# Second-product low weight halves in the feed-forward blocks: moved from VectorE subtraction to a ScalarE negated copy plus a Pool accumulate DMA

A Trainium2 kernel in raw Bass, reviewed for correctness before it was run.

## The reference

~~~python
import math
import jax, jax.numpy as jnp
from jax import lax
import numpy as np
D_MODEL = 1024
BATCH = 1
SEQ = 512
DEPTH = 2
N_MEM = 256
D_MIX = D_MODEL
D_DIFF = D_MIX // 2
N_DIFF_HEADS = 4
DIFF_V_DIM = D_DIFF // N_DIFF_HEADS
DIFF_QK_DIM = DIFF_V_DIM // 2
ROPE_DIM = DIFF_QK_DIM // 4
ROPE_THETA = 500000.0
D_GMLP = D_MIX - D_DIFF
N_GMLP_GROUPS = 4
GMLP_GROUP_DIM = D_GMLP // N_GMLP_GROUPS
CHUNK = 128
Q_BLOCK = 128
N_CROSS_HEADS = 4
CROSS_HEAD_DIM = D_MODEL // N_CROSS_HEADS
D_FF = ((8 * D_MODEL // 3 + 255) // 256) * 256
D_IN = 3 * D_DIFF + 2 * D_GMLP
NORM_EPS = 1e-6
NEG_INF = -1e30
kernel_name = 'hybrid_diffattn_gmlp_macaron'
def rms_norm(x, g):
    xf = x.astype(jnp.float32)
    y = xf * lax.rsqrt(jnp.mean(xf * xf, axis=-1, keepdims=True) + NORM_EPS)
    return (y * g.astype(jnp.float32)).astype(x.dtype)
def layer_norm(x, g, b):
    xf = x.astype(jnp.float32)
    mu = jnp.mean(xf, axis=-1, keepdims=True)
    xc = xf - mu
    y = xc * lax.rsqrt(jnp.mean(xc * xc, axis=-1, keepdims=True) + NORM_EPS)
    return (y * g.astype(jnp.float32) + b.astype(jnp.float32)).astype(x.dtype)
def swiglu(x, wgu, wd):
    gate, up = jnp.split(x @ wgu, 2, axis=-1)
    return (jax.nn.silu(gate) * up) @ wd
def rope_tables(positions):
    inv_freq = 1.0 / (ROPE_THETA ** (jnp.arange(0, ROPE_DIM, 2, dtype=jnp.float32) / ROPE_DIM))
    ang = positions.astype(jnp.float32)[..., None] * inv_freq
    return jnp.cos(ang), jnp.sin(ang)
def partial_rope(t, cos, sin):
    c = cos[:, :, None, None, :].astype(t.dtype)
    s = sin[:, :, None, None, :].astype(t.dtype)
    half = ROPE_DIM // 2
    t1 = t[..., :half]
    t2 = t[..., half:ROPE_DIM]
    return jnp.concatenate([t1 * c - t2 * s, t2 * c + t1 * s, t[..., ROPE_DIM:]], axis=-1)
def diff_attention(q, k, v, lam):
    b, s = q.shape[0], q.shape[1]
    nb = s // Q_BLOCK
    k1 = k[..., 0, :].transpose(0, 2, 1, 3)
    k2 = k[..., 1, :].transpose(0, 2, 1, 3)
    vh = v.transpose(0, 2, 1, 3)
    qb = (q * (DIFF_QK_DIM ** -0.5)).reshape(b, nb, Q_BLOCK, N_DIFF_HEADS, 2, DIFF_QK_DIM)
    qb = qb.transpose(1, 0, 3, 4, 2, 5)
    key_pos = jnp.arange(s)
    lam32 = lam.astype(jnp.float32)
    def one_block(args):
        qblk, start = args
        q_pos = start + jnp.arange(Q_BLOCK)
        causal = key_pos[None, :] <= q_pos[:, None]
        s1 = jnp.einsum('bhqd,bhkd->bhqk', qblk[:, :, 0], k1).astype(jnp.float32)
        s2 = jnp.einsum('bhqd,bhkd->bhqk', qblk[:, :, 1], k2).astype(jnp.float32)
        p1 = jax.nn.softmax(jnp.where(causal, s1, NEG_INF), axis=-1)
        p2 = jax.nn.softmax(jnp.where(causal, s2, NEG_INF), axis=-1)
        w = (p1 - lam32 * p2).astype(vh.dtype)
        return jnp.einsum('bhqk,bhkd->bhqd', w, vh)
    out = lax.map(one_block, (qb, jnp.arange(nb) * Q_BLOCK))
    return out.transpose(1, 0, 3, 2, 4).reshape(b, s, N_DIFF_HEADS, DIFF_V_DIM)
def chunked_spatial_gating(u, v, ws, bs, ln_g, ln_b):
    b, s = u.shape[0], u.shape[1]
    vn = layer_norm(v, ln_g, ln_b)
    vc = vn.reshape(b, s // CHUNK, CHUNK, N_GMLP_GROUPS, GMLP_GROUP_DIM)
    causal = jnp.tril(jnp.ones((CHUNK, CHUNK), dtype=bool))
    w = jnp.where(causal[None], ws, 0)
    mixed = jnp.einsum('gts,bnsgc->bntgc', w, vc) + bs.T[None, None, :, :, None]
    return (u * mixed.reshape(b, s, N_GMLP_GROUPS, GMLP_GROUP_DIM)).reshape(b, s, D_GMLP)
def cross_attention(hn, mem_n, wq, wkv, wo):
    b, s = hn.shape[0], hn.shape[1]
    m = mem_n.shape[1]
    q = (hn @ wq).reshape(b, s, N_CROSS_HEADS, CROSS_HEAD_DIM)
    kv = (mem_n @ wkv).reshape(b, m, 2, N_CROSS_HEADS, CROSS_HEAD_DIM)
    sc = jnp.einsum('bshd,bmhd->bhsm', q, kv[:, :, 0]).astype(jnp.float32) * (CROSS_HEAD_DIM ** -0.5)
    p = jax.nn.softmax(sc, axis=-1).astype(hn.dtype)
    o = jnp.einsum('bhsm,bmhd->bshd', p, kv[:, :, 1]).reshape(b, s, D_MODEL)
    return o @ wo
def setup_inputs(seed: int = 0) -> dict:
    key = jax.random.key(seed)
    ks = jax.random.split(key, 32)
    f32 = jnp.float32
    def nrm(k, shape, fan_in):
        return jax.random.normal(k, shape, f32) * (fan_in ** -0.5)
    def gain(k, shape):
        return 1.0 + 0.02 * jax.random.normal(k, shape, f32)
    L = DEPTH
    return {
        'x': jax.random.normal(ks[0], (BATCH, SEQ, D_MODEL), f32),
        'mem': jax.random.normal(ks[1], (BATCH, N_MEM, D_MODEL), f32),
        'positions': jnp.broadcast_to(jnp.arange(SEQ, dtype=jnp.int32)[None, :], (BATCH, SEQ)),
        'ffn1_norm': gain(ks[2], (L, D_MODEL)),
        'ffn1_wgu': nrm(ks[3], (L, D_MODEL, 2 * D_FF), D_MODEL),
        'ffn1_wd': nrm(ks[4], (L, D_FF, D_MODEL), D_FF),
        'mix_norm': gain(ks[5], (L, D_MODEL)),
        'w_in': nrm(ks[6], (L, D_MODEL, D_IN), D_MODEL),
        'lam_q1': 0.1 * jax.random.normal(ks[7], (L, DIFF_QK_DIM), f32),
        'lam_k1': 0.1 * jax.random.normal(ks[8], (L, DIFF_QK_DIM), f32),
        'lam_q2': 0.1 * jax.random.normal(ks[9], (L, DIFF_QK_DIM), f32),
        'lam_k2': 0.1 * jax.random.normal(ks[10], (L, DIFF_QK_DIM), f32),
        'subln': gain(ks[11], (L, DIFF_V_DIM)),
        'gmlp_ln_g': gain(ks[12], (L, N_GMLP_GROUPS, GMLP_GROUP_DIM)),
        'gmlp_ln_b': 0.02 * jax.random.normal(ks[13], (L, N_GMLP_GROUPS, GMLP_GROUP_DIM), f32),
        'gmlp_ws': nrm(ks[14], (L, N_GMLP_GROUPS, CHUNK, CHUNK), CHUNK),
        'gmlp_bs': gain(ks[15], (L, N_GMLP_GROUPS, CHUNK)),
        'w_out': nrm(ks[16], (L, D_MIX, D_MODEL), D_MIX),
        'cross_norm': gain(ks[17], (L, D_MODEL)),
        'mem_norm': gain(ks[18], (L, D_MODEL)),
        'cross_wq': nrm(ks[19], (L, D_MODEL, D_MODEL), D_MODEL),
        'cross_wkv': nrm(ks[20], (L, D_MODEL, 2 * D_MODEL), D_MODEL),
        'cross_wo': nrm(ks[21], (L, D_MODEL, D_MODEL), D_MODEL),
        'ffn2_norm': gain(ks[22], (L, D_MODEL)),
        'ffn2_wgu': nrm(ks[23], (L, D_MODEL, 2 * D_FF), D_MODEL),
        'ffn2_wd': nrm(ks[24], (L, D_FF, D_MODEL), D_FF),
        'final_norm': gain(ks[25], (D_MODEL,)),
    }
def reference(x, mem, positions, ffn1_norm, ffn1_wgu, ffn1_wd, mix_norm, w_in,
              lam_q1, lam_k1, lam_q2, lam_k2, subln, gmlp_ln_g, gmlp_ln_b, gmlp_ws,
              gmlp_bs, w_out, cross_norm, mem_norm, cross_wq, cross_wkv, cross_wo,
              ffn2_norm, ffn2_wgu, ffn2_wd, final_norm):
    b, s = x.shape[0], x.shape[1]
    cos, sin = rope_tables(positions)
    h = x
    for i in range(DEPTH):
        h = h + 0.5 * swiglu(rms_norm(h, ffn1_norm[i]), ffn1_wgu[i], ffn1_wd[i])
        hn = rms_norm(h, mix_norm[i])
        proj = hn @ w_in[i]
        q, k, v, gu, gv = jnp.split(
            proj, [D_DIFF, 2 * D_DIFF, 3 * D_DIFF, 3 * D_DIFF + D_GMLP], axis=-1)
        q = partial_rope(q.reshape(b, s, N_DIFF_HEADS, 2, DIFF_QK_DIM), cos, sin)
        k = partial_rope(k.reshape(b, s, N_DIFF_HEADS, 2, DIFF_QK_DIM), cos, sin)
        v = v.reshape(b, s, N_DIFF_HEADS, DIFF_V_DIM)
        lam_init = 0.8 - 0.6 * math.exp(-0.3 * i)
        lam = (jnp.exp(jnp.sum(lam_q1[i].astype(jnp.float32) * lam_k1[i].astype(jnp.float32)))
               - jnp.exp(jnp.sum(lam_q2[i].astype(jnp.float32) * lam_k2[i].astype(jnp.float32)))
               + lam_init)
        attn = diff_attention(q, k, v, lam)
        attn = (rms_norm(attn, subln[i]) * (1.0 - lam_init)).reshape(b, s, D_DIFF)
        gu = jax.nn.gelu(gu, approximate=False).reshape(b, s, N_GMLP_GROUPS, GMLP_GROUP_DIM)
        gv = jax.nn.gelu(gv, approximate=False).reshape(b, s, N_GMLP_GROUPS, GMLP_GROUP_DIM)
        gm = chunked_spatial_gating(gu, gv, gmlp_ws[i], gmlp_bs[i], gmlp_ln_g[i], gmlp_ln_b[i])
        h = h + jnp.concatenate([attn, gm], axis=-1) @ w_out[i]
        h = h + cross_attention(rms_norm(h, cross_norm[i]), rms_norm(mem, mem_norm[i]),
                                cross_wq[i], cross_wkv[i], cross_wo[i])
        h = h + 0.5 * swiglu(rms_norm(h, ffn2_norm[i]), ffn2_wgu[i], ffn2_wd[i])
    return rms_norm(h, final_norm)
_drawn_inputs = setup_inputs
def setup_inputs(seed=0):
    import zlib
    import numpy as np
    out = dict(_drawn_inputs(seed))
    spreads = {}
    factors = {'ffn1_norm': 4.313,
     'lam_q2': 5.189,
     'subln': 4.606,
     'gmlp_ln_g': 8.0,
     'gmlp_ln_b': 8.0,
     'gmlp_bs': 5.954,
     'cross_norm': 8.0,
     'mem_norm': 8.0,
     'ffn2_norm': 6.488,
     'final_norm': 2.816}
    for name, (base, spread) in spreads.items():
        noise = np.random.default_rng([zlib.crc32(name.encode()), seed]).standard_normal(out[name].shape)
        drawn = base * np.exp(spread * noise) if base else spread * noise
        out[name] = __import__('jax').numpy.asarray(drawn.astype(out[name].dtype))
    for name, factor in factors.items():
        out[name] = (out[name] * factor).astype(out[name].dtype)
    return out
~~~

## The kernel before

This version passed the check below.

Parts that the change does not touch are left out, as marked.

~~~python
import math
from contextlib import ExitStack
import numpy as np
import concourse.bass as bass
from concourse import mybir
P = 128
D = 1024
S = 512
M = 256
LAYERS = 2
FF = 2816
KT = D // P
ST = S // P
MT = M // P
HT = FF // P
HK = HT // 2
HEADS = 4
HALF = 8
EPS = 1e-6
QK_SCALE = 64.0 ** -0.5
CROSS_SCALE = 256.0 ** -0.5
NEG = -1e30
UP1 = 0
GV = UP1 + 20
QQ = GV + 2
KK = QQ + 2
GU = KK + 2
VV = GU + 2
CK = VV + 2
CV = CK + 4
WO = CV + 4
WQ = WO + 4
CO = WQ + 4
UP2 = CO + 4
UNITS = UP2 + 20
assert UNITS % 2 == 0
STAGES = 4
BULK = 168 * 128
G_FFN1, G_FINAL, G_MIX, G_CROSS, G_FFN2, G_MEM, G_SUBLN = 0, 16, 24, 40, 56, 72, 88
HS = S // 2
FAST = 18
WHOLE = HT - FAST
CHUNKS = 8
FFN_UNITS = 20
# ... lines 45 to 57 left out
FFN_ORDER = ffn_order()
FFN_AT = {name: n for n, name in enumerate(name for name in FFN_ORDER if name[0] != "S")}
# ... lines 60 to 74 left out
def macaron_kernel(nc, x, mem, positions, ffn1_norm, ffn1_wgu, ffn1_wd, mix_norm, w_in,
# ... lines 76 to 81 left out
    ALU = mybir.AluOpType
    ACT = mybir.ActivationFunctionType
    AX = mybir.AxisListType
    ds = bass.ds
    ctx = ExitStack()
    with ctx:
        def sem(name):
            return ctx.enter_context(nc.semaphore(name))
# ... lines 90 to 151 left out
        form_lo = sb("form_lo", [P, 2048], f32r, w_lo_at + 192)
        sraw = [sb("sraw0", [P, 2048], f32, w_hi_at + 8 * K1 + 256), sb("sraw1", [P, 2048], f32, w_lo_at + 8 * K1 + 256)]
        sums = sb("sums", [P, 4, S], f32, sumsq_at)
        G = sb("G", [P, 2, S], f32, aux_at)
        U = sb("U", [P, 2, S], f32, aux_at + 4 * K1)
# ... lines 157 to 166 left out
        Gn = sb("Gn", [P, S], f32, sh + 83 * K1)
        more_hi = sb("more_hi", [P, 2, 1536], f32r, sh + 64 * K1 + 64)
        more_lo = sb("more_lo", [P, 2, 1536], f32r, sh + 76 * K1 + 192)
        assert sh + 88 * K1 + 192 <= 229344, sh + 88 * K1
        gu = sb("gu", [P, HEADS, S], f32, sh)
# ... lines 172 to 215 left out
        FIN_BANK = (0, 2, 4, 6)
        STAT_BANK, STAT_COL = FIN_BANK[2] + 1, 3 * P
        ps = ctx.enter_context(nc.psum_tensor("ps", [P, 8, 512], f32))
# ... lines 219 to 261 left out
        s_loaded = [sem("s_loaded0"), sem("s_loaded1")]
        s_split = sem("s_split")
        first_rounded = sem("first_rounded")
        first_forms = sem("first_forms")
        second_rounded = sem("second_rounded")
        second_forms = sem("second_forms")
        first_product = sem("first_product")
        second_product = sem("second_product")
        g0_read = sem("g0_read")
        g0_scaled = sem("g0_scaled")
        b_copied = sem("b_copied")
        c_copied = sem("c_copied")
        u1_read = sem("u1_read")
        u0_read = sem("u0_read")
        x_read = sem("x_read")
        fast_silu = sem("fast_silu")
        fast_scaled = sem("fast_scaled")
        fast_prod = sem("fast_prod")
        n_gated = sem("n_gated")
        n_silu = sem("n_silu")
        n_scaled = sem("n_scaled")
        n_read = sem("n_read")
        n_done = sem("n_done")
        wn_rounded = sem("wn_rounded")
        wn_ready = sem("wn_ready")
        d_done = sem("d_done")
        d_read = sem("d_read")
        hid_rounded = sem("hid_rounded")
        hid_ready = sem("hid_ready")
        small_loaded = sem("small_loaded")
        ws_masked = sem("ws_masked")
        gelu_ready = sem("gelu_ready")
        var_ready = sem("var_ready")
        rstd_ready = sem("rstd_ready")
        vn_final = sem("vn_final")
        vn_rounded = sem("vn_rounded")
        vn_ready = sem("vn_ready")
        qk_copied = sem("qk_copied")
        qk_roped = sem("qk_roped")
        qk_turned = sem("qk_turned")
        qkT_rounded = sem("qkT_rounded")
# ... lines 303 to 353 left out
        CHAIN = ST * 4 + 2 * ST + ST + 16 * 3 + HEADS * 2 + 1 + 2 * HEADS
# ... lines 355 to 405 left out
        def _(sp):
# ... lines 407 to 427 left out
            def ffn_loads(L, up, wgu, wd):
                F = 2 * L + (up == UP2)
                for kind, i in FFN_ORDER:
                    if kind == "S":
                        if i < 2:
                            sp.wait_ge(w_used, used(L, up + 1))
                        else:
                            sp.wait_ge(s_split, fast_no(F, i - 2))
                        col = fast_tile(i) * P
                        for a, c in ((1024, col), (0, col + FF)):
                            sp.dma_start(sraw[i % 2][:, a:a + 1024].rearrange("p (k c) -> p k c", c=P),
                                         wgu[L, :, c:c + P].rearrange("(k p) c -> p k c", p=P)).then_inc(s_loaded[i % 2], 16)
                        continue
# ... lines 441 to 481 left out
        def _(pool):
            pool.memset(ident[:, :], 0.0).then_inc(setup_pool, 1)
            pool.memset(ones[:, :], 1.0).then_inc(setup_pool, 1)
            pool.memset(rb[:, 0:3 * P], 0.0).then_inc(setup_pool, 1)
            pool.memset(m_half[:, :], -0.5).then_inc(setup_pool, 1)
            pool.wait_ge(setup_pool, 4)
            pool.affine_select(out=ident[:, :], in_=ident[:, :], compare_op=ALU.not_equal, fill=1.0,
                               base=0, pattern=[[-1, P]], channel_multiplier=1).then_inc(setup_pool, 1)
            for n, shift in enumerate((0, -64, 64)):
                last = pool.affine_select(out=rb[:, n * P:(n + 1) * P], in_=rb[:, n * P:(n + 1) * P],
                                          compare_op=ALU.is_ge, fill=NEG, base=shift, pattern=[[-1, P]],
                                          channel_multiplier=1)
            last.then_inc(setup_pool, 1)
            def clear_sum(first_sum):
                pool.memset(sumsq[:, :], 0.0).then_inc(sum_ready, 1)
            def add_square(sq_no, before, m2):
                pool.wait_ge(sq_ready, sq_no)
                pool.wait_ge(sum_ready, before)
                pool.tensor_tensor(out=sumsq[:, :], in0=sumsq[:, :], in1=tmp[:, m2, :], op=ALU.add)\
                    .then_inc(sum_ready, 1)
            def inverse_rms(n):
                pool.wait_ge(ms_ready, n)
                pool.tensor_tensor(out=rtok[:, :], in0=msq[:, :], in1=m_half[:, 0:ST], op=ALU.pow)\
                    .then_inc(r_ready, 1)
            def stage_sums(L, stage, stats_before):
                if L * 4 + stats_before > 1:
                    pool.wait_ge(stat_done, L * 4 + stats_before - 1)
                if stage in (0, 3):
                    pool.wait_ge(second_forms, fast_no(2 * L + stage // 3, FAST - 1))
                clear_sum(0)
                for m in range(KT):
                    if (L, stage, m) != (LAYERS - 1, 3, KT - 1):
                        add_square(tile_no(L, stage, m) - KT, sum_no(L, stage, m) - 1, m % 2)
            for L in range(0, LAYERS):
                inverse_rms(L * 4 + 1)
                stage_sums(L, 0, 1)
                inverse_rms(L * 4 + 2)
                pool.wait_ge(small_loaded, L * 64 + 64)
                pool.affine_select(out=wsr[:, :, :], in_=wsr[:, :, :], compare_op=ALU.is_ge, fill=0.0,
                                   base=0, pattern=[[0, HEADS], [-1, P]], channel_multiplier=1)\
                    .then_inc(ws_masked, 1)
                pool.wait_ge(var_ready, L + 1)
                pool.tensor_tensor(out=rstd[:, :, :], in0=vareps[:, :, :],
                                   in1=m_half[:, :].rearrange("p (a b) -> p a b", b=HEADS), op=ALU.pow)\
                    .then_inc(rstd_ready, 1)
                pool.wait_ge(mem_ms_ready, L + 1)
                pool.tensor_tensor(out=mss[:, 2, :], in0=mss[:, 1, :], in1=m_half[:, 0:MT], op=ALU.pow)\
                    .then_inc(mem_r_ready, 1)
                for hd in range(HEADS):
                    pool.wait_ge(oms_ready, L * 4 + hd + 1)
                    pool.tensor_tensor(out=rh[:, :], in0=msh[:, :], in1=m_half[:, 0:ST], op=ALU.pow)\
                        .then_inc(rh_powered, 1)
                    pool.wait_ge(rh_powered, L * 4 + hd + 1)
                    pool.tensor_tensor(out=rh[:, :], in0=rh[:, :], in1=rs[:, hd, 0, :], op=ALU.mult)\
                        .then_inc(rh_ready, 1)
                stage_sums(L, 1, 2)
                inverse_rms(L * 4 + 3)
                stage_sums(L, 2, 3)
                inverse_rms(L * 4 + 4)
                stage_sums(L, 3, 4)
            inverse_rms(LAYERS * 4 + 1)
        @block.scalar
        def _(act):
            def load_gains(dst, src):
                act.dma_start(dst, src).then_inc(gains_loaded, 16)
            act.dma_start(rows[G_FFN1:G_FFN1 + LAYERS * KT, :], ffn1_norm.rearrange("l (t p) -> (l t) p", p=P))\
               .then_inc(ffn1_gain_loaded, 16)
            for col, g in ((G_MIX, mix_norm), (G_CROSS, cross_norm), (G_FFN2, ffn2_norm),
                           (G_MEM, mem_norm)):
                load_gains(rows[col:col + LAYERS * KT, :], g.rearrange("l (t p) -> (l t) p", p=P))
            load_gains(rows[G_FINAL:G_FINAL + KT, :], final_norm.rearrange("(t p) -> t p", p=P))
            load_gains(rows[G_SUBLN:G_SUBLN + LAYERS, :], subln)
            act.dma_start(pos_i[:, :], positions[0].rearrange("(t p) -> t p", p=P)).then_inc(pos_loaded, 16)
            for n, v in enumerate([lam_q1, lam_k1, lam_q2, lam_k2]):
                act.dma_start(lam_in[:, n, :], v.rearrange("l d -> (l d)").unsqueeze(0).to_broadcast([P, LAYERS * 64]))\
# ... lines 557 to 563 left out
            def round_tile(no, m, gcol):
                act.wait_ge(h_ready, no)
                act.activation(hn_hi[:, slice(m, m + 1), :], h[:, slice(m, m + 1), :], ACT.Copy,
                               scale=gains[:, slice(gcol, gcol + 1)]).then_inc(hn_rounded, 1)
            def square_tile(m, b, sum_before):
                if sum_before > 0:
# ... lines 570 to 630 left out
            def ffn(L, f, up, stage, rb_no, gain, next_gain, next_unit):
                F = 2 * L + f
# ... lines 633 to 638 left out
                def pair_scaled(k):
                    if k >= 2:
                        act.wait_ge(t_made, F * 12 + 3 * (k - 1))
                    for b in range(2):
                        last = act.activation(tb[:, k % 2, b, :], h[:, k + 4 * b, :], ACT.Copy,
                                              scale=gains[:, gain + k + 4 * b:gain + k + 4 * b + 1])
                    last.then_inc(t_scaled, 1)
                def pair_rounded(k):
# ... lines 647 to 666 left out
                def first_plain(q):
                    wait_sraw(q)
                    if q:
                        act.wait_ge(first_product, step_no(F, q - 1, 1))
                    else:
                        act.wait_ge(w_used, base + 5)
                    act.activation(form_hi[:, 0:1024], sraw[q % 2][:, 1024:2048], ACT.Copy).then_inc(first_rounded, 1)
                def first_sums(q):
                    if q:
                        act.wait_ge(first_product, step_no(F, q - 1, 3))
                    act.wait_ge(form_summed, 3 * (fast_no(F, q) - 1) + 2)
                    act.activation(form_hi[:, 1024:2048], sums[:, 2:4, :].rearrange("p a c -> p (a c)"), ACT.Copy)\
                       .then_inc(first_rounded, 1)
                def second_plain(q):
                    if q < 2:
                        act.wait_ge(n_done, F + 1)
                    else:
                        act.wait_ge(second_product, step_no(F, q - 2, 3))
                    act.activation(more_hi[:, q % 2, 1024:1536], sraw[q % 2][:, 512:1024], ACT.Copy).then_inc(second_rounded, 1)
                def second_sums(q):
                    act.wait_ge(form_summed, 3 * fast_no(F, q))
                    act.activation(more_hi[:, q % 2, 0:1024], sums[:, 0:2, :].rearrange("p a c -> p (a c)"), ACT.Copy)\
                       .then_inc(second_rounded, 1)
                def copy_y(q):
                    act.wait_ge(first_product, step_no(F, q, 1))
                    if q >= 2:
                        act.wait_ge(hid_ready, hid_no(F, fast_tile(q - 2)))
                    else:
                        act.wait_ge(t_ready, F * 4 + 4)
                    act.activation(G[:, q % 2, 0:HS], ps[:, pair(q) + 1, HS:S], ACT.Copy).then_inc(y_copied, 1)
                def copy_b(q):
                    act.wait_ge(first_product, step_no(F, q, 2))
                    if q >= 2:
                        act.wait_ge(fast_prod, fast_no(F, q - 2))
                    act.activation(U[:, q % 2, 0:HS], ps[:, pair(q), 0:HS], ACT.Copy).then_inc(b_copied, 1)
                def copy_c(q):
                    act.wait_ge(second_product, step_no(F, q, 1))
                    act.activation(U[:, q % 2, HS:S], ps[:, pair(q), 0:HS], ACT.Copy).then_inc(c_copied, 1)
# ... lines 705 to 757 left out
                first_sums(0)
                second_plain(0)
                whole_silu(3)
                second_sums(0)
                whole_hid(3)
                down_round(1, 0)
                down_round(1, 1)
                for n in range(FAST):
# ... lines 766 to 773 left out
                    if n == 0:
                        second_plain(1)
                        second_sums(1)
                    else:
                        copy_c(n - 1)
# ... lines 779 to 793 left out
                    if n and n + 1 < FAST:
                        second_plain(n + 1)
                        second_sums(n + 1)
                final = (L, f) == (LAYERS - 1, 1)
                fast_hid(FAST - 2)
# ... lines 799 to 801 left out
                act.wait_ge(second_product, step_no(F, FAST - 2, 3))
                act.activation(more_hi[:, 0, :], raw[:, u % 2, 0:1536], ACT.Copy).then_inc(w_rounded, FFN_UNITS - 3)
                fast_silu_(FAST - 1)
                down_round(CHUNKS - 1, 1)
                fast_hid(FAST - 1)
                def round_next(n):
                    u = next_unit + n
                    act.wait_ge(w_loaded[n], 32 * (L * (UNITS // 2) + u // 2 + 1))
                    if n:
                        act.wait_ge(s_split, fast_no(F, FAST - 1))
                    else:
                        act.wait_ge(first_product, step_no(F, FAST - 1, 3))
                    act.activation(w_hi[:, n, :], raw[:, n, :], ACT.Copy).then_inc(w_rounded, 1)
                act.wait_ge(second_forms, fast_no(F, FAST - 1))
                for m in range(KT):
                    if m == 2 and not final:
# ... lines 818 to 828 left out
            for L in range(0, LAYERS):
# ... lines 830 to 845 left out
                for t in range(ST):
                    act.activation(k_tok[:, t, :], ps[:, t, :], ACT.Gelu, scale=rtok[:, t:t + 1])\
                       .then_inc(gelu_ready, 1)
                for t in range(MT):
# ... lines 850 to 865 left out
                for t in range(ST):
                    act.activation(q_tok[:, t, :], ps[:, 4 + t, :], ACT.Copy, scale=rtok[:, t:t + 1])\
                       .then_inc(qk_copied, 1)
                round_unit(L, GU)
# ... lines 870 to 876 left out
                for t in range(ST):
                    act.activation(k_tok[:, t, :], ps[:, t, :], ACT.Copy, scale=rtok[:, t:t + 1])\
                       .then_inc(qk_copied, 1)
                def gelu_gu(half):
# ... lines 881 to 902 left out
                def round_mg(half):
                    act.wait_ge(mem_turned, L * 2 + half + 1)
                    for n in range(4):
                        m = 4 * half + n
                        act.activation(mg_hi[:, m, :], ps[:, 4 + n // 2, (n % 2) * M:(n % 2 + 1) * M], ACT.Copy,
                                       scale=gains[:, slice(L * KT + G_MEM + m, L * KT + G_MEM + m + 1)]).then_inc(mg_rounded, 1)
                round_gm(0)
                round_gm(1)
# ... lines 911 to 915 left out
                for t in range(ST):
                    if t < ST - 1:
                        act.wait_ge(v_done, L * 3 + t + 1)
                    else:
                        act.wait_ge(w_used, used(L, VV + 1))
                    act.activation(v_hi[:, t, :], ps[:, t, :], ACT.Copy, scale=rtok[:, t:t + 1])\
                       .then_inc(v_rounded, 1)
                round_unit(L, CK + 1)
# ... lines 924 to 934 left out
                def exponentials(s):
                    qb, b = s % 4, s % 2
                    N = (qb + 1) * P
# ... lines 938 to 1026 left out
            for t in (0, 2):
                for c in range(2):
                    act.activation(o_sb[:, t, c * 512:(c + 1) * 512], ps[:, FIN_BANK[t] + c, :],
                                   ACT.Copy, scale=rtok[:, t:t + 1]).then_inc(fin_ready, 1)
        @block.vector
        def _(dve):
# ... lines 1033 to 1048 left out
            def add_tile(products, m, bank, factor):
                dve.wait_ge(w_used, products)
                dve.scalar_tensor_tensor(out=h[:, slice(m, m + 1), :], in0=ps[:, bank:bank + 1, :], scalar=factor,
                                         in1=h[:, slice(m, m + 1), :], op0=ALU.mult, op1=ALU.add).then_inc(h_ready, 1)
            def low_tile(no, m, gcol):
                dve.wait_ge(hn_rounded, no)
# ... lines 1055 to 1058 left out
            def mean_square(n, bank, col=0):
                dve.wait_ge(stat_done, n - 1)
                dve.tensor_scalar(msq[:, :], ps[:, bank, col:col + ST], 1.0 / D, EPS, ALU.mult, ALU.add)\
                   .then_inc(ms_ready, 1)
            done = [0]
# ... lines 1064 to 1101 left out
            dve.wait_ge(x_squared, ST)
            dve.tensor_scalar(msq[:, :], xsq[:, :], 1.0 / D, EPS, ALU.mult, ALU.add).then_inc(ms_ready, 1)
            dve.wait_ge(setup_pe, 3)
            setup(dve.tensor_copy(pos_t[:, :], ps[:, 7, LAYERS * KT:LAYERS * KT + ST]))
            dve.wait_ge(lam_loaded, 16 * 4)
            for n in range(2):
                setup(dve.tensor_tensor(out=lam_pr[:, n, :, :],
                                        in0=lam_in[:, 2 * n, :].rearrange("p (l d) -> p l d", d=64),
                                        in1=lam_in[:, 2 * n + 1, :].rearrange("p (l d) -> p l d", d=64), op=ALU.mult))
            dve.tensor_reduce(lam_s[:, :, :], lam_pr[:, :, :, :], AX.X, ALU.add).then_inc(lam_sums_ready, 1)
            split_unit(0, 1)
            def angles():
# ... lines 1114 to 1116 left out
                setup(dve.tensor_scalar(ang[:, 1, :, :], ang[:, 0, :, :], 1.0 / (2 * math.pi), None, ALU.mult))
                setup(dve.tensor_scalar(ang[:, 1, :, :], ang[:, 1, :, :], magic, None, ALU.add))
                setup(dve.tensor_scalar(ang[:, 1, :, :], ang[:, 1, :, :], -magic, None, ALU.add))
                c1 = 6.28125
                c2 = float(round((2 * math.pi - c1) * 2 ** 20) / 2 ** 20)
                c3 = 2 * math.pi - c1 - c2
                for c in (c1, c2, c3):
                    setup(dve.scalar_tensor_tensor(out=ang[:, 0, :, :], in0=ang[:, 1, :, :], scalar=-c,
                                                   in1=ang[:, 0, :, :], op0=ALU.mult, op1=ALU.add))
                setup(dve.tensor_scalar(ang[:, 1, :, :], ang[:, 0, :, :], 3.1415925, -3.1415925, ALU.min, ALU.max))
                setup(dve.tensor_scalar(ang[:, 2, :, :], ang[:, 1, :, :], -1.0, None, ALU.mult))
                setup(dve.tensor_tensor(out=ang[:, 2, :, :], in0=ang[:, 2, :, :], in1=ang[:, 1, :, :], op=ALU.max))
                dve.tensor_scalar(ang[:, 2, :, :], ang[:, 2, :, :], -1.0, math.pi / 2, ALU.mult, ALU.add)\
                   .then_inc(angles_ready, 1)
            angles()
            def head_gains():
# ... lines 1133 to 1137 left out
                for l in range(LAYERS):
                    setup(dve.tensor_scalar(neg_lam[:, l:l + 1], neg_lam[:, l:l + 1], -(0.8 - 0.6 * math.exp(-0.3 * l)),
                                            None, ALU.add))
            def ffn(L, f, up, stage, stat_no, next_gain, next_unit):
                F = 2 * L + f
                base = unit_no(L, up)
                final = (L, f) == (LAYERS - 1, 1)
                def pair_made(k):
# ... lines 1146 to 1153 left out
                    dve.wait_ge(t_made, no + 2)
                    dve.tensor_tensor(out=t[3], in0=t[1], in1=b[2], op=ALU.add).then_inc(t_made, 1)
                def pair_low(k):
                    dve.wait_ge(t_rounded, F * 4 + k + 1)
# ... lines 1158 to 1190 left out
                def gate0(q):
                    dve.wait_ge(y_copied, fast_no(F, q))
                    dve.tensor_tensor(out=G[:, q % 2, 0:HS], in0=ps[:, pair(q), 0:HS], in1=G[:, q % 2, 0:HS], op=ALU.add)\
                       .then_inc(g0_read, 1)
                def gate0_scale(q):
# ... lines 1196 to 1221 left out
                def form_sums(q):
                    dve.wait_ge(s_loaded[q % 2], 32 * (F * (FAST // 2) + q // 2 + 1))
                    if F or q:
                        dve.wait_ge(second_forms, fast_no(F, q) - 1)
                    no = 3 * (fast_no(F, q) - 1)
                    a21, a22, a11, a12 = (sraw[q % 2][:, n * 512:(n + 1) * 512] for n in range(4))
                    dve.tensor_tensor(out=sums[:, 1:3, :], in0=sraw[q % 2][:, 512:1536].rearrange("p (a c) -> p a c", c=512),
                                      in1=a21.unsqueeze(1).to_broadcast([P, 2, 512]), op=ALU.add)\
                       .then_inc(form_summed, 1)
                    dve.wait_ge(form_summed, no + 1)
                    dve.tensor_tensor(out=sums[:, 3, :], in0=sums[:, 1, :], in1=a11, op=ALU.add).then_inc(form_summed, 1)
                    dve.wait_ge(form_summed, no + 2)
                    dve.tensor_tensor(out=sums[:, 0, :], in0=sums[:, 3, :], in1=a12, op=ALU.add).then_inc(form_summed, 1)
                def first_plain(q):
                    dve.wait_ge(first_rounded, 2 * (fast_no(F, q) - 1) + 1)
                    dve.tensor_tensor(out=form_lo[:, 0:1024], in0=sraw[q % 2][:, 1024:2048],
                                      in1=form_hi[:, 0:1024].bitcast(f32), op=ALU.subtract).then_inc(first_forms, 1)
                def first_sums(q):
                    dve.wait_ge(first_rounded, 2 * fast_no(F, q))
                    dve.tensor_tensor(out=form_lo[:, 1024:2048], in0=sums[:, 2:4, :].rearrange("p a c -> p (a c)"),
                                      in1=form_hi[:, 1024:2048].bitcast(f32), op=ALU.subtract).then_inc(first_forms, 1)
                def second_plain(q):
                    dve.wait_ge(second_rounded, 2 * (fast_no(F, q) - 1) + 1)
                    dve.tensor_tensor(out=more_lo[:, q % 2, 1024:1536], in0=sraw[q % 2][:, 512:1024],
                                      in1=more_hi[:, q % 2, 1024:1536].bitcast(f32), op=ALU.subtract).then_inc(s_split, 1)
                def second_sums(q):
                    dve.wait_ge(second_rounded, 2 * fast_no(F, q))
                    dve.tensor_tensor(out=more_lo[:, q % 2, 0:1024], in0=sums[:, 0:2, :].rearrange("p a c -> p (a c)"),
                                      in1=more_hi[:, q % 2, 0:1024].bitcast(f32), op=ALU.subtract).then_inc(second_forms, 1)
                def third_split(half):
                    u = up + FFN_AT["N", 3]
                    dve.wait_ge(wn_rounded, wn_rounded_no(F, 1 + half))
                    dve.tensor_tensor(out=n3_half(n3_lo, half), in0=n3_half(raw[:, u % 2, :], half),
                                      in1=n3_half(n3_hi, half).bitcast(f32), op=ALU.subtract)\
                       .then_inc((wn_ready, w_split)[half], 1)
                def down_split(c, p):
                    u = up + FFN_AT["DA" if p < 2 else "DB", c]
                    dve.wait_ge(wn_rounded, wn_rounded_no(F, 3 + 4 * c + p))
                    dve.tensor_tensor(out=piece(wn_lo, hid_lo, c, p), in0=raw_quarter(u, p, len(chunk_tiles(c))),
                                      in1=piece(wn_hi, hid_hi, c, p).bitcast(f32), op=ALU.subtract)\
                       .then_inc((wn_ready, w_split)[p % 2], 2 if (c, p) == (CHUNKS - 1, 1) else 1)
                def add_part(c, m):
                    dve.wait_ge(d_done, d_no(F, c, m))
                    if c:
                        dve.wait_ge(d_read, d_read_no(F, c - 1, m))
                    dve.scalar_tensor_tensor(out=h[:, m, :], in0=ps[:, down_bank(c, m), :], scalar=0.5, in1=h[:, m, :],
                                             op0=ALU.mult, op1=ALU.add).then_inc(d_read, 1)
                def add_gap(n, gap):
                    c, ends = gap_ends(n, gap)
                    for m in ends:
                        add_part(c, m)
                def add_last(m):
                    dve.wait_ge(d_done, d_no(F, CHUNKS - 1, m))
                    dve.wait_ge(d_read, d_read_no(F, CHUNKS - 2, m))
                    dve.scalar_tensor_tensor(out=h[:, m, :], in0=ps[:, down_bank(CHUNKS - 1, m), :], scalar=0.5,
                                             in1=h[:, m, :], op0=ALU.mult, op1=ALU.add).then_inc(h_ready, 1)
                at_first = (L, f) == (0, 0)
                def first_pairs():
# ... lines 1280 to 1287 left out
                if at_first:
# ... lines 1289 to 1305 left out
                    pair_low(2)
                    pair_low(3)
                    down_split(0, 2)
                    whole_gate(2)
                    down_split(0, 3)
                    whole_scale(2)
                    whole_product(2)
                    form_sums(0)
                    whole_low(2)
                    first_plain(0)
                    add_part(0, 0)
                    first_sums(0)
                    add_part(0, 1)
                    whole_gate(3)
                    add_part(0, 2)
                    second_plain(0)
                    add_part(0, 3)
                    whole_scale(3)
                    whole_product(3)
                    add_part(0, 4)
                    second_sums(0)
                    add_part(0, 5)
                    whole_low(3)
                    add_part(0, 6)
                    down_split(1, 0)
                    add_part(0, 7)
                    down_split(1, 1)
                else:
                    slot_low(3, "N", 2, 0, 2048)
                    dve.wait_ge(rb_ready, L * 3 + (1 if f == 0 else 3))
                    whole_gate(0)
                    third_split(0)
                    whole_scale(0)
                    whole_product(0)
                    third_split(1)
                    whole_low(0)
# ... lines 1342 to 1346 left out
                    whole_low(1)
                    pair_made(2)
                    pair_made(3)
                    pair_low(2)
                    pair_low(3)
                    down_split(0, 2)
                    whole_gate(2)
                    down_split(0, 3)
                    whole_scale(2)
                    whole_product(2)
                    form_sums(0)
                    whole_low(2)
                    first_plain(0)
                    first_sums(0)
                    whole_gate(3)
                    second_plain(0)
                    whole_scale(3)
                    add_part(0, 0)
                    whole_product(3)
                    add_part(0, 1)
                    second_sums(0)
                    add_part(0, 2)
                    whole_low(3)
                    add_part(0, 3)
                    down_split(1, 0)
                    add_part(0, 4)
                    down_split(1, 1)
                    add_part(0, 5)
                    add_part(0, 6)
                    add_part(0, 7)
                for n in range(FAST):
                    c, r = gap_products(n)[0], (n - 4) % 3 if n >= 4 else None
                    if n == 0 and not at_first:
                        form_sums(1)
                    if n >= 2:
                        fast_product_(n - 2)
                        second_plain(n)
                    if n == 4:
                        down_split(c, 0)
                    if n >= 2:
                        hid_low(fast_tile(n - 2), G[:, n % 2, :])
                    if n:
                        add_gap(n - 1, 2)
                    if n >= 4:
                        second_sums(n)
                    gate0(n)
                    gate0_scale(n)
                    if n in (2, 3):
                        second_sums(n)
                    if n == 0 and at_first:
                        form_sums(1)
                    if n + 1 < FAST:
                        first_plain(n + 1)
                    if n == 0:
                        second_plain(1)
                        second_sums(1)
                        first_sums(1)
                        add_gap(0, 1)
                        down_split(1, 2)
                    elif n < 4:
                        form_sums(n + 1)
                        up1(n - 1)
                        add_gap(n, 0)
                        if n == 1:
                            down_split(1, 3)
                        gate1(n - 1)
                        first_sums(n + 1)
                        up0(n - 1)
                        fast_scale(n - 1)
                    else:
                        up1(n - 1)
# ... lines 1418 to 1442 left out
                u = up + FFN_UNITS - 1
                dve.tensor_tensor(out=more_lo[:, 0, :], in0=raw[:, u % 2, 0:1536], in1=more_hi[:, 0, :].bitcast(f32),
                                  op=ALU.subtract)
                gate1(FAST - 1)
# ... lines 1447 to 1482 left out
            for L in range(0, LAYERS):
# ... lines 1484 to 1493 left out
                for t in range(ST):
# ... lines 1495 to 1502 left out
                    link(last)
                dve.tensor_scalar(vareps[:, :, :], mv[:, :, :, 1], EPS, None, ALU.add).then_inc(var_ready, 1)
                dve.wait_ge(mem_sq_ready, L * 2 + 2)
                dve.tensor_scalar(mss[:, 1, :], mss[:, 0, :], 1.0 / D, EPS, ALU.mult, ALU.add).then_inc(mem_ms_ready, 1)
                split_unit(L, KK)
                dve.wait_ge(rstd_ready, L + 1)
                for t in range(ST):
# ... lines 1510 to 1513 left out
                    link(dve.tensor_tensor(out=k_tok[:, t, :], in0=k_tok[:, t, :], in1=ln_g[:, :], op=ALU.mult))
                    dve.tensor_tensor(out=k_tok[:, t, :], in0=k_tok[:, t, :], in1=ln_b[:, :], op=ALU.add)\
                       .then_inc(vn_final, 1)
                for t in range(ST):
# ... lines 1518 to 1527 left out
                def rotate(n, tok):
# ... lines 1529 to 1536 left out
                    dve.tensor_tensor(out=part[:, :, 0:HALF], in0=a[:, :, 0:HALF], in1=b[:, :, HALF:], op=ALU.subtract)
                    dve.tensor_tensor(out=part[:, :, HALF:], in0=a[:, :, HALF:], in1=b[:, :, 0:HALF], op=ALU.add)\
                       .then_inc(qk_roped, 1)
                    dve.wait_ge(qk_roped, L * 8 + n + 1)
# ... lines 1541 to 1568 left out
                def gate_chunk(t):
# ... lines 1570 to 1572 left out
                    if t >= 2:
                        dve.wait_ge(gm_ready, L * 4 + t - 1)
                    link(dve.tensor_tensor(out=tmp[:, t % 2, :], in0=ps[:, 6 + t % 2, :], in1=bs_b[:, :], op=ALU.add))
                    dve.tensor_tensor(out=tmp[:, t % 2, :].rearrange("p (g c) -> p g c", c=P),
                                      in0=tmp[:, t % 2, :].rearrange("p (g c) -> p g c", c=P),
# ... lines 1578 to 1617 left out
                def maxima(s):
                    qb, b = s % 4, s % 2
                    N = (qb + 1) * P
# ... lines 1621 to 1631 left out
                def attn_weights(s):
                    hd, qb, b = s // 4, s % 4, s % 2
                    N = (qb + 1) * P
# ... lines 1635 to 1755 left out
        def _(pe):
# ... lines 1757 to 1801 left out
            def ffn(L, f, up, stage):
                F = 2 * L + f
# ... lines 1804 to 1954 left out
                def fast_step(q, *parts):
                    b = q % 2
                    X, W, Y = ps[:, pair(q), 0:HS], ps[:, pair(q) + 1, 0:HS], ps[:, pair(q) + 1, HS:S]
# ... lines 1958 to 1981 left out
                    if 4 in parts:
                        pe.wait_ge(second_forms, fast_no(F, q))
                        pe.wait_ge(b_copied, fast_no(F, q))
                        fast_part(X, 512, more, mixed(0), False).then_inc(second_product, 1)
# ... lines 1986 to 1988 left out
                    if 6 in parts:
                        pe.wait_ge(s_split, fast_no(F, q))
                        pe.wait_ge(u1_read, fast_no(F, q))
                        fast_part(W, 1024, more, mixed(3), False).then_inc(second_product, 1)
# ... lines 1993 to 2051 left out
            for L in range(0, LAYERS):
# ... lines 2053 to 2175 left out
                for s in range(19):
                    late = s % 4 == 1 and s > 1
                    if s < 16:
                        hd, qb, b = s // 4, s % 4, s % 2
                        N = (qb + 1) * P
# ... lines 2181 to 2329 left out
_INS = ['x', 'mem', 'positions', 'ffn1_norm', 'ffn1_wgu', 'ffn1_wd', 'mix_norm', 'w_in', 'lam_q1', 'lam_k1',
        'lam_q2', 'lam_k2', 'subln', 'gmlp_ln_g', 'gmlp_ln_b', 'gmlp_ws', 'gmlp_bs', 'w_out', 'cross_norm',
        'mem_norm', 'cross_wq', 'cross_wkv', 'cross_wo', 'ffn2_norm', 'ffn2_wgu', 'ffn2_wd', 'final_norm']
def kernel(**inputs):
# ... lines 2334 to 2339 left out
    for name in _INS:
        a = _np.ascontiguousarray(inputs[name])
        arrays[f"in_{name}_dram"] = a
        args.append(nc.dram_tensor(f"in_{name}_dram", a.shape, _mybir.dt.from_np(a.dtype), kind="ExternalInput").ap())
    args.append(nc.dram_tensor("out_dram", (1, S, D), _mybir.dt.float32, kind="ExternalOutput").ap())
# ... lines 2345 to 2348 left out
~~~

## The change

The change takes the low-half computation for the second group of fast-product weight forms off VectorE. ScalarE writes the rounded form to `more_hi` and its negation to `more_lo`. A Pool-issued accumulating DMA then adds the unrounded source to `more_lo`, leaving source minus rounded source. Pool waits on a new semaphore, `low_added`, after each transfer and then raises `s_split` and `second_forms` in place of VectorE, so VectorE loses two subtractions per fast tile.

~~~diff
--- before.py
+++ after.py
@@ -283,8 +283,9 @@
         n_read = sem("n_read")
         n_done = sem("n_done")
         wn_rounded = sem("wn_rounded")
         wn_ready = sem("wn_ready")
+        low_added = sem("low_added")
         d_done = sem("d_done")
         d_read = sem("d_read")
         hid_rounded = sem("hid_rounded")
         hid_ready = sem("hid_ready")
@@ -511,10 +512,23 @@
                 clear_sum(0)
                 for m in range(KT):
                     if (L, stage, m) != (LAYERS - 1, 3, KT - 1):
                         add_square(tile_no(L, stage, m) - KT, sum_no(L, stage, m) - 1, m % 2)
+            def second_lows(F):
+                for q in range(FAST):
+                    b = q % 2
+                    pool.wait_ge(second_rounded, 2 * (fast_no(F, q) - 1) + 1)
+                    pool.dma_start(more_lo[:, b, 1024:1536], sraw[b][:, 512:1024], accum_op=ALU.add).then_inc(low_added, 16)
+                    pool.wait_ge(low_added, 16 * (2 * fast_no(F, q) - 1))
+                    pool.sem_inc(s_split, 1)
+                    pool.wait_ge(second_rounded, 2 * fast_no(F, q))
+                    pool.dma_start(more_lo[:, b, 0:1024], sums[:, 0:2, :].rearrange("p a c -> p (a c)"), accum_op=ALU.add)\
+                        .then_inc(low_added, 16)
+                    pool.wait_ge(low_added, 16 * 2 * fast_no(F, q))
+                    pool.sem_inc(second_forms, 1)
             for L in range(0, LAYERS):
                 inverse_rms(L * 4 + 1)
+                second_lows(2 * L)
                 stage_sums(L, 0, 1)
                 inverse_rms(L * 4 + 2)
                 pool.wait_ge(small_loaded, L * 64 + 64)
                 pool.affine_select(out=wsr[:, :, :], in_=wsr[:, :, :], compare_op=ALU.is_ge, fill=0.0,
@@ -537,8 +551,9 @@
                 stage_sums(L, 1, 2)
                 inverse_rms(L * 4 + 3)
                 stage_sums(L, 2, 3)
                 inverse_rms(L * 4 + 4)
+                second_lows(2 * L + 1)
                 stage_sums(L, 3, 4)
             inverse_rms(LAYERS * 4 + 1)
         @block.scalar
         def _(act):
@@ -681,13 +696,16 @@
                     if q < 2:
                         act.wait_ge(n_done, F + 1)
                     else:
                         act.wait_ge(second_product, step_no(F, q - 2, 3))
-                    act.activation(more_hi[:, q % 2, 1024:1536], sraw[q % 2][:, 512:1024], ACT.Copy).then_inc(second_rounded, 1)
+                    act.activation(more_hi[:, q % 2, 1024:1536], sraw[q % 2][:, 512:1024], ACT.Copy)
+                    act.activation(more_lo[:, q % 2, 1024:1536], sraw[q % 2][:, 512:1024], ACT.Copy, scale=-1.0)\
+                       .then_inc(second_rounded, 1)
                 def second_sums(q):
                     act.wait_ge(form_summed, 3 * fast_no(F, q))
-                    act.activation(more_hi[:, q % 2, 0:1024], sums[:, 0:2, :].rearrange("p a c -> p (a c)"), ACT.Copy)\
-                       .then_inc(second_rounded, 1)
+                    act.activation(more_hi[:, q % 2, 0:1024], sums[:, 0:2, :].rearrange("p a c -> p (a c)"), ACT.Copy)
+                    act.activation(more_lo[:, q % 2, 0:1024], sums[:, 0:2, :].rearrange("p a c -> p (a c)"), ACT.Copy,
+                                   scale=-1.0).then_inc(second_rounded, 1)
                 def copy_y(q):
                     act.wait_ge(first_product, step_no(F, q, 1))
                     if q >= 2:
                         act.wait_ge(hid_ready, hid_no(F, fast_tile(q - 2)))
@@ -1239,16 +1257,8 @@
                 def first_sums(q):
                     dve.wait_ge(first_rounded, 2 * fast_no(F, q))
                     dve.tensor_tensor(out=form_lo[:, 1024:2048], in0=sums[:, 2:4, :].rearrange("p a c -> p (a c)"),
                                       in1=form_hi[:, 1024:2048].bitcast(f32), op=ALU.subtract).then_inc(first_forms, 1)
-                def second_plain(q):
-                    dve.wait_ge(second_rounded, 2 * (fast_no(F, q) - 1) + 1)
-                    dve.tensor_tensor(out=more_lo[:, q % 2, 1024:1536], in0=sraw[q % 2][:, 512:1024],
-                                      in1=more_hi[:, q % 2, 1024:1536].bitcast(f32), op=ALU.subtract).then_inc(s_split, 1)
-                def second_sums(q):
-                    dve.wait_ge(second_rounded, 2 * fast_no(F, q))
-                    dve.tensor_tensor(out=more_lo[:, q % 2, 0:1024], in0=sums[:, 0:2, :].rearrange("p a c -> p (a c)"),
-                                      in1=more_hi[:, q % 2, 0:1024].bitcast(f32), op=ALU.subtract).then_inc(second_forms, 1)
                 def third_split(half):
                     u = up + FFN_AT["N", 3]
                     dve.wait_ge(wn_rounded, wn_rounded_no(F, 1 + half))
                     dve.tensor_tensor(out=n3_half(n3_lo, half), in0=n3_half(raw[:, u % 2, :], half),
@@ -1317,14 +1327,12 @@
                     first_sums(0)
                     add_part(0, 1)
                     whole_gate(3)
                     add_part(0, 2)
-                    second_plain(0)
                     add_part(0, 3)
                     whole_scale(3)
                     whole_product(3)
                     add_part(0, 4)
-                    second_sums(0)
                     add_part(0, 5)
                     whole_low(3)
                     add_part(0, 6)
                     down_split(1, 0)
@@ -1358,14 +1366,12 @@
                     whole_low(2)
                     first_plain(0)
                     first_sums(0)
                     whole_gate(3)
-                    second_plain(0)
                     whole_scale(3)
                     add_part(0, 0)
                     whole_product(3)
                     add_part(0, 1)
-                    second_sums(0)
                     add_part(0, 2)
                     whole_low(3)
                     add_part(0, 3)
                     down_split(1, 0)
@@ -1379,28 +1385,21 @@
                     if n == 0 and not at_first:
                         form_sums(1)
                     if n >= 2:
                         fast_product_(n - 2)
-                        second_plain(n)
                     if n == 4:
                         down_split(c, 0)
                     if n >= 2:
                         hid_low(fast_tile(n - 2), G[:, n % 2, :])
                     if n:
                         add_gap(n - 1, 2)
-                    if n >= 4:
-                        second_sums(n)
                     gate0(n)
                     gate0_scale(n)
-                    if n in (2, 3):
-                        second_sums(n)
                     if n == 0 and at_first:
                         form_sums(1)
                     if n + 1 < FAST:
                         first_plain(n + 1)
                     if n == 0:
-                        second_plain(1)
-                        second_sums(1)
                         first_sums(1)
                         add_gap(0, 1)
                         down_split(1, 2)
                     elif n < 4:
~~~

## The check

The check is the build for the chip, then a run in the instruction-level simulator with its race detector on. The run must end, and the outputs must be finite and agree with the reference within bounds. The ways it can end:

A. it passes
B. a data race: two accesses to the same memory (SBUF, PSUM or DRAM) that nothing orders, a PSUM bank conflict among them
C. a semaphore race: a wait that different increments can meet, or an increment or clear that is not ordered with a wait and can change what the wait sees
D. deadlock or hang: instructions wait on each other for ever, whether the build finds the cycle, the simulator stops, or the run times out
E. NaN or inf turns up in an output or on the way
F. wrong values: finite, but they differ from the reference by more than the check allows
G. a read of memory that was never written or still holds another tile's data, or an access out of bounds
H. the build refuses the kernel: no space, an operand or instruction that the hardware rules do not allow, or a check of the builder such as low-precision accumulation
I. the chip stops the program with an error

## The review, before the run

**Numerics.** ScalarE writes `-round(x)` into `more_lo` with `scale=-1.0`, and the DMA adds `x`, giving `x - round(x)`. The remainder is short enough that a final cast to f32r should lose almost nothing. One doubt remains: if the cast were applied to the source before the add, the low half would be zero. The Trainium skill's DMA page lists both accumulate and cast as features of Pool-issued DMAs, and this one uses both (f32 into f32r).

**Counts.** There are two DMAs per tile, each adding 16. Pool waits `16 * (2 * fast_no - 1)` and then `16 * 2 * fast_no`, so only one transfer is in flight at a time. `second_rounded` still rises twice per tile. `s_split` and `second_forms` still rise once per tile, now only from Pool. The final count is 16·2·72 = 2304. No count mismatch found.

**Deadlock.** `second_lows` sits after the `inverse_rms` that each FFN needs and before `stage_sums`. Pool had no other work there. `form_sums(q+1)` waits for Pool's `second_forms(q)`, which needs ScalarE's `second_sums(q)` and `form_sums(q)`. No cycle.

**`more_lo` and `more_hi`.** ScalarE waits `second_product, step_no(F, q - 2, 3)`, or `n_done` for q < 2, before overwriting. PE waits on `second_forms` and `s_split`, which follow the DMA's completion. The first `activation` carries no increment, but the second one on the same engine does, as elsewhere in this kernel.

`Gn` at `sh + 83K` overlaps `more_lo[:, 1, 208:720]`. ScalarE's `second_sums(1)` waits for all of `form_sums(1)`, which VectorE issues after `whole_low(3)`, so that reuse is covered.

**`sums`.** Pool's DMA reads planes 0 and 1. The next `form_sums` waits `second_forms`. The later sum clear runs on Pool after its own transfers. Safe.

**`sraw`, the least trusted place.** SP reloads a slot after `sp.wait_ge(s_split, fast_no(F, i - 2))`. Formerly VectorE raised `s_split(q)` in `second_plain(q)`, after its own `form_sums(q)` and `first_plain(q)`. The increment therefore also proved that VectorE had finished reading `sraw[q % 2]`. Now it proves only that ScalarE's `second_plain(q)` and Pool's DMA have finished.

- For q ≥ 2, VectorE issues `first_plain(q)` before `form_sums(q)`. ScalarE appears to pass `first_sums(q)`, with its wait for two of the three sums, before `second_plain(q)`. The third sum, which reads `a12` (columns 1536:2048), needs a later link such as the silu wait.
- For q = 0, ScalarE runs `first_sums(0)` and then `second_plain(0)`. It has waited for `form_summed` 2 and `n_done`. VectorE's third sum and `first_plain(0)`, which reads columns 1024:2048, come later and are not covered.
- For q = 1 the gap is wider. ScalarE's `second_plain(1)` waits for `n_done` and has no `form_summed` wait of its own. VectorE's `form_sums(1)` reads all of `sraw[1]` and `first_plain(1)` reads half of it. Nothing in the shown Pool or ScalarE code puts either before `s_split(1)`.

The load for tile 3 then writes `sraw[1]`, starting with columns 1024:2048. Timing probably keeps them apart, since Pool's transfer and SP's load each cost about 2 µs. A semaphore-based race detector does not credit timing.

The one rescue is `FFN_ORDER`. If SP must first issue a load that depends on `down_split(1, 3)`, the q = 1 pair is ordered. Tile 3 is needed at step 2, so it more likely comes before that load.

**Build.** Each DMA is 128 contiguous rows of 2 or 4 KiB, so descriptor count is no concern. Accumulate into f32r and `sem_inc` are small risks.

A: 0.27, B: 0.52, C: 0.03, D: 0.03, E: 0.01, F: 0.05, G: 0.01, H: 0.07, I: 0.01

Forecast: B

## The result

The version failed with a data race.

~~~text
RaceCondition: Single-core race (core 0)
WRITE(sraw1_94) without proper synchronization with prior op READ(sraw1_94) which is DVE instruction #115, but this WRITE is only synchronized with DVE instructions through #109. The current op is SDMA packets on HWDGE queue of SP (qSPDynamicHW) engines 0,1,2,3,4,5,6,7,8,9,10,11,12,13,14,15 (#34 on engine 0).
Prior Instruction I-5321 : DVE TensorTensor wait:S[first_rounded]>=3 out=[dt.float32r@form_lo_92_set:[[2048, 128], [1, 1024]]] in=[dt.float32@sraw1_94_set+1024:[[2048, 128], [1, 1024]], dt.float32@form_hi_91_set:[[2048, 128], [1, 1024]]] op=AluOpType.subtract  update:S[first_forms]++1
Current Instruction I-207 :  SP DMACopy wait:S[s_split]>=2 out=[dt.float32@sraw1_94_set+1024:[[2048, 128], [128, 8], [1, 128]]] in=[dt.float32@in_ffn1_wgu_dram_set+896:[[5632, 128], [720896, 8], [1, 128]]] queue=qSPDynamicHW mode=Copy oob_is_err=True cce_op=AluOpType.bypass single_packet=False ant_dge_precooked=True  update:S[s_loaded1]+=16
~~~

## The repair

A later version passed the same check. Against the failing version:

~~~diff
--- before.py
+++ after.py
@@ -428,18 +428,19 @@
                     sp.dma_start(dst[:, a:b, :], src.rearrange("(t p) c -> p t c", p=P)).then_inc(w_loaded[u % 2], 16)
             def ffn_loads(L, up, wgu, wd):
                 F = 2 * L + (up == UP2)
                 for kind, i in FFN_ORDER:
                     if kind == "S":
                         if i < 2:
                             sp.wait_ge(w_used, used(L, up + 1))
                         else:
                             sp.wait_ge(s_split, fast_no(F, i - 2))
+                            sp.wait_ge(first_forms, 2 * fast_no(F, i - 2))
                         col = fast_tile(i) * P
                         for a, c in ((1024, col), (0, col + FF)):
                             sp.dma_start(sraw[i % 2][:, a:a + 1024].rearrange("p (k c) -> p k c", c=P),
                                          wgu[L, :, c:c + P].rearrange("(k p) c -> p k c", p=P)).then_inc(s_loaded[i % 2], 16)
                         continue
                     u = up + FFN_AT[kind, i]
                     if (L, u) == (0, 0):
                         first_load()
                     elif kind == "N":
~~~

## Why

The fault lies in the meaning of `s_split`, not in its count. SP reuses a `sraw` slot behind one wait, `sp.wait_ge(s_split, fast_no(F, i - 2))`.

Before the change, VectorE raised `s_split` in its own `second_plain(q)`. By then VectorE had already issued `form_sums(q)` and `first_plain(q)`, which also read `sraw[q % 2]`. For q = 1 the order in loop trip n = 0 was `form_sums(1)`, `first_plain(1)`, `second_plain(1)`. The one increment therefore also proved that VectorE's earlier reads were over.

The change deletes that VectorE function and raises the semaphore from Pool with `pool.sem_inc(s_split, 1)`. Pool gets there after `second_rounded` and the wait on `low_added`. That proves ScalarE's two copies and Pool's accumulating DMA are done. In the shown code nothing on that path waits for VectorE's `first_plain(1)`.

The message fits tile 1 of the first FFN:

- The earlier read waits `first_rounded>=3`. The code waits for `2 * (fast_no(F, q) - 1) + 1`, so `fast_no` is 2, which is F = 0, q = 1. It reads `sraw1` from element 1024 for 1024 elements and writes `form_lo`, which is `first_plain(1)`.
- The later write waits `s_split>=2`, so `i - 2` is 1 and `i` is 3. Its source offset 896 is 7 · 128, in line with `col = fast_tile(i) * P`. It is the first of the two loads for `i`, into columns 1024:2048.

The tool says the load is ordered after VectorE only through #109, while the read is #115. With `s_split` at 2, tile 3's data may land in `sraw1` while VectorE still has to read tile 1's.

The repair adds one line, `sp.wait_ge(first_forms, 2 * fast_no(F, i - 2))`. For `i` = 3 this waits for 4. `first_forms` rises to 1 and 2 for tile 0, to 3 after `first_plain(1)` and to 4 after `first_sums(1)`.

In trips 1 to 3 VectorE issues `first_plain(n + 1)` before `form_sums(n + 1)`, so the odd count alone would not cover the three sums. `first_sums` follows both in VectorE's order.

The new wait also takes in ScalarE's `first_plain` read, because VectorE's half waits on `first_rounded`. The old `s_split` wait remains and covers ScalarE's and Pool's reads of columns 512:1024.

This is a cure: the load now waits for every reader shown. It does not merely quiet the checker.

Nothing else differs between the failing and the passing version. The negated copy, the accumulate into `more_lo`, `low_added`, the `sem_inc` calls and the place of `second_lows` therefore pass as they stand once the wait is added. Of these, raising `s_split` from Pool is the step that lost the ordering.

The evidence leaves three points open. One is which instruction is #109. Another is whether the three sums of `form_sums(1)` were also unordered. They come directly before `first_plain(1)` in the first FFN, so it is likely, but the tool reports one pair only. The last is whether the `i` = 2 load into `sraw0` was safe through lines left out. It was not the pair reported.

## On a chip

It could do harm on a chip: if the load lands between ScalarE's `first_plain(1)` copy and VectorE's read, VectorE subtracts tile 1's rounded form from tile 3's weights, and `form_lo` is silently wrong. This rests on the code and on the Trainium skill's page "Trainium Architecture — The Big Picture", which says that engines run in parallel and synchronise only through semaphores. No run shown says whether real timing would ever let the load win.

## The review in hindsight

The review was right, in letter and in place. The deciding step was to ask what the old increment had proved beyond its name: "The increment therefore also proved that VectorE had finished reading `sraw[q % 2]`. Now it proves only that ScalarE's `second_plain(q)` and Pool's DMA have finished." It then singled out q = 1, `first_plain(1)` and the load of tile 3 "starting with columns 1024:2048", which is the pair the tool printed.

Two statements went further than the lines allow. It called tile 0's reads "not covered", yet the tool reported the `i` = 3 load and not the `i` = 2 load; that slot may be ordered by lines left out. "Timing probably keeps them apart" had no computed time for VectorE behind it, only a DMA cost.

On the doubt about accumulating into f32r, the later version keeps that DMA unchanged and passes, so it builds and its values stay within the bounds in the simulator. No run shown tests it on a chip.

## What to carry to other kernels

When a semaphore increment moves to another engine, list everything the old engine had issued before it. Waiters may have relied on that program order as well as on the named operation, and an unchanged count does not preserve it. For each buffer reused behind such a wait, name all its readers and make sure the wait, or a second one, follows the last read of each. Check the count against every ordering the loop uses, separately for each reading engine, and for a read by a DMA that nothing else orders wait for that DMA's own full count.
